# A change to a kernel

A Trainium2 kernel in Tile. Each change is traced through the code before it is run; then its result is given, and at the end why.

## The inputs

From the reference program:

~~~python
D_MODEL = 1024
BATCH = 1
SEQ = 512
DEPTH = 2
MLA_HEADS = 8
QK_NOPE_DIM = 64
QK_ROPE_DIM = 32
V_HEAD_DIM = 64
Q_LORA_RANK = 384
KV_LORA_RANK = 256
ROPE_THETA = 10000.0
Q_BLOCK = 128
MLA_WIDTH = MLA_HEADS * V_HEAD_DIM
POOL_WINDOWS = (2, 4, 8, 16)
POOL_GROUP_DIM = 64
POOL_WIDTH = len(POOL_WINDOWS) * POOL_GROUP_DIM
SG_HEADS = 4
SG_HEAD_DIM = 64
SG_WIDTH = SG_HEADS * SG_HEAD_DIM
SG_CHUNK = 128
D_MIX = MLA_WIDTH + POOL_WIDTH + SG_WIDTH
IN_COLS = Q_LORA_RANK + KV_LORA_RANK + QK_ROPE_DIM + POOL_WIDTH + 2 * SG_WIDTH
D_FF = -(-(8 * D_MODEL) // (3 * 256)) * 256
EPS = 1e-6
GRID_W = 64
CTX_LEN = 256
N_EVEN = (DEPTH + 1) // 2
N_ODD = DEPTH // 2
H_A = 4
DK_A = 128
DV_A = 128
H_B = 4
DK_B = 64
DV_B = 128
CONV_W = 3
CHUNK = 32
MIX_W = H_A * DV_A + H_B * DV_B
N_HEADS_C = 8
N_KV_C = 2
GROUP_C = N_HEADS_C // N_KV_C
HEAD_DIM = 128
AXIS_DIM = HEAD_DIM // 2
D_QKV_C = (N_HEADS_C + 2 * N_KV_C) * HEAD_DIM
D_FF_2 = ((8 * D_MODEL // 3 + 255) // 256) * 256
def setup_inputs(seed=0):
    out = dict(first_inputs(seed))
    for name, value in second_inputs(seed + 1).items():
        if name != "x":
            out[name + "_2"] = value
    return out
def setup_inputs(seed=0):
    import zlib
    import numpy as np
    out = dict(_drawn_inputs(seed))
    spreads = {}
    factors = {'q_norm': 8.0,
     'kv_norm': 6.834,
     'norm_g_2': 2.742,
     'hgrn_lb_2': 4.798,
     'ab_out_g_2': 8.0,
     'attn_qk_g_2': 8.0}
    for name, (base, spread) in spreads.items():
        noise = np.random.default_rng([zlib.crc32(name.encode()), seed]).standard_normal(out[name].shape)
        drawn = base * np.exp(spread * noise) if base else spread * noise
        out[name] = __import__('jax').numpy.asarray(drawn.astype(out[name].dtype))
    for name, factor in factors.items():
        out[name] = (out[name] * factor).astype(out[name].dtype)
    return out
~~~

## The kernel

This version passes the check below. Parts that the changes do not touch are left out, as marked.

~~~python
from contextlib import ExitStack
import numpy as np
import concourse.bass as bass
import concourse.tile as tile
from concourse import mybir
F32 = mybir.dt.float32
F32R = mybir.dt.float32r
I32 = mybir.dt.int32
AF = mybir.ActivationFunctionType
ALU = mybir.AluOpType
AX = mybir.AxisListType
PSUM = bass.MemoryType.PSUM
P = 128
S = 512
SC = 256
T2 = S + SC
KD = 8
NF = 22
# ... lines 19 to 25 stand in the diff
    kt = w.shape[0] // P
    wz = np.concatenate([w, np.zeros((w.shape[0], 1), w.dtype)], axis=1)
    out = []
    for c in cols:
        b = wz[:, np.asarray(c)].reshape(kt, P, -1).transpose(1, 0, 2)
        out.append(b.reshape(-1))
    return out
def _rng(a, n=P):
    return list(range(a, a + n))
def _down(w):
    out, f = [], 0
    for g in GROUPS:
        b = w[f * P:(f + g) * P].reshape(g, P, KD, P)
        for d in range(0, KD, 2):
            out.append(b[:, :, d:d + 2].transpose(1, 2, 0, 3).reshape(-1))
# ... lines 41 to 43 left out
class _Units:
    def __init__(self, src):
        self.src, self.at, self.parts = src, 0, []
    def add(self, key, arrs):
        for n, b in enumerate(arrs):
            OFF[(self.src, key, n)] = self.at
            self.at += b.size
            self.parts.append(b.reshape(-1))
    def array(self):
        return np.concatenate(self.parts)
def _ffn(w, l, wg, wu, wd):
# ... lines 55 to 58 left out
    for n, grp in enumerate(GROUPS):
        for _ in range(grp):
# ... lines 61 to 63 left out
def _pack_first(i):
# ... lines 65 to 67 left out
    w = _Units("w1")
    for l in range(2):
        wi = i["w_in"][l]
        t1, t2 = _rng(640, 16), _rng(656, 16)
        w.add(("kv", l), _units(wi, [_rng(384), _rng(512)]))
# ... lines 73 to 79 left out
        for h in range(8):
            b = h * 96
            hc.append(_rng(b, 64) + _rng(b + 64, 16) + _rng(b + 80, 16) + _rng(b + 80, 16) + _rng(b + 64, 16))
# ... lines 83 to 88 left out
        w.add(("sgv", l), list(wi[:, 1184:1440].reshape(2, 4, P, 256).transpose(0, 2, 1, 3)))
        w.add(("o", l), _units(i["w_o"][l], [_rng(d * P) for d in range(8)]))
        _ffn(w, l, i["w_gate"][l], i["w_up"][l], i["w_down"][l])
    a["w1"] = w.array()
# ... lines 93 to 105 left out
    v.append(_cols(i["final_norm"]))
# ... lines 107 to 109 left out
V1 = dict(mix=0, q=8, kv=11, pool=13, sg=15, ffn=17)
NV1 = 25
def _pack_second(i):
# ... lines 113 to 150 left out
    a["vec2"] = np.concatenate(v, axis=1)
    return a
V2 = dict(c=0, adab=16, ng=112, conv=176, gb=188, lb=189, og=213, qk=221)
NV2 = 223
def _constants():
# ... lines 156 to 165 left out
    for j in range(2):
        rows = np.zeros((P, S), np.float32)
        for k in range(2):
            wdw = (2, 4, 8, 16)[2 * j + k]
            lo = np.clip(t - wdw // 2, 0, S)
            hi = np.clip(t + wdw - wdw // 2, 0, S)
            rows[64 * k:64 * k + 64] = 1.0 / (hi - lo).astype(np.float32)
        cnt.append(rows)
    m = np.arange(P)
    same = (m[:, None] // 32) == (m[None, :] // 32)
# ... lines 176 to 199 left out
class Body:
    def __init__(self, tc, ctx, ap):
# ... lines 202 to 204 left out
        pool = lambda name, bufs=1, **k: ctx.enter_context(tc.tile_pool(name=name, bufs=bufs, **k))
        self.pc = pool("const")
        self.pw = pool("weights")
        self.cst = self.pc.tile([P, 132], F32, tag="cst", name="cst")
        nc.sync.dma_start(self.cst, ap["cst"])
        self.ident = self.cst[:, 0:P]
# ... lines 211 to 214 left out
        self.vec2 = self.pc.tile([P, NV2], F32, tag="vec2", name="vec2")
        nc.sync.dma_start(self.vec2, ap["vec2"])
        self.epsc = self.pc.tile([P, 1], F32, tag="epsc", name="epsc")
        nc.vector.memset(self.epsc, EPS)
        self.ada = [self.pc.tile([P, 48, 2], F32, tag=f"ada{l}", name=f"ada{l}") for l in range(2)]
        self.mod = [[self.pc.tile([P, 8, 2], F32, tag=f"mod{l}{j}", name=f"mod{l}{j}") for j in range(4)] for l in range(2)]
    def nm(self, s):
        self.n += 1
        return f"{s}_{self.n}"
# ... lines 224 to 230 stand in the diff
        nc.scalar.activation(hi[:, :n], raw[:, :n], AF.Copy)
        nc.vector.tensor_tensor(lo[:, :n], raw[:, :n], hi[:, :n].bitcast(F32), ALU.subtract)
        return hi, lo
    def mm(self, out, ah, al, bh, bl, start, stop):
        t = self.nc.tensor
        t.matmul(out, ah, bh, start=start, stop=False, skip_group_check=True)
        t.matmul(out, ah, bl, start=False, stop=False, skip_group_check=True)
        t.matmul(out, al, bh, start=False, stop=stop, skip_group_check=True)
    def split(self, hi, lo, src):
        nc = self.nc
        nc.scalar.activation(hi, src, AF.Copy)
        nc.vector.tensor_tensor(lo, src, hi.bitcast(F32), ALU.subtract)
    def split_scaled(self, hi, lo, src, col):
        nc = self.nc
        nc.scalar.activation(hi, src, AF.Copy, scale=col)
        nc.vector.scalar_tensor_tensor(lo, src, col, hi.bitcast(F32), ALU.mult, ALU.subtract)
    def banks(self, n, pairs=0):
        es = ExitStack()
        self.ps = es.enter_context(self.tc.tile_pool(name=self.nm("psum"), bufs=1, space=PSUM, reuse_waits="tile"))
        self.nb, self.np2 = n, pairs
        return es
    def aux(self):
        return self.ps.tile([P, 512], F32, tag="b", bufs=self.nb, name=self.nm("b"))
    def pair(self):
        return self.ps.tile([P, 2, 512], F32, tag="p", bufs=self.np2, name=self.nm("p"))
    def mmtile(self):
        return Banks(self.aux(), self.aux())
    def rstd(self, out, v):
        nc = self.nc
        nc.scalar.activation(out, v, AF.Ln)
        nc.scalar.activation(out, out, AF.Exp, scale=-0.5)
    def load_x(self):
        for k in range(KD):
            self.nc.sync.dma_start(self.x[k], self.ap["xT"][k * P:(k + 1) * P, :])
    def feed1(self, k, gcol, h, sq, acc):
        nc = self.nc
        xs = self.x[k]
        if k == 0:
            nc.scalar.activation(acc, xs, AF.Square)
        else:
            t = sq.tile([P, S], F32, tag="sq", bufs=2, name=self.nm("sq"))
            nc.scalar.activation(t, xs, AF.Square)
            nc.gpsimd.tensor_tensor(acc, acc, t, ALU.add)
        if h is not None:
            self.split_scaled(h[k][0], h[k][1], xs, self.vec1[:, gcol + k:gcol + k + 1])
    def stats1(self, pool, acc):
        nc = self.nc
        ps = self.aux()
        nc.tensor.matmul(ps, self.ones, acc, start=True, stop=True)
        v = pool.tile([P, S], F32, tag="v1", bufs=1, name=self.nm("v1"))
        r = pool.tile([P, S], F32, tag="r1", bufs=1, name=self.nm("r1"))
        nc.vector.tensor_scalar(v, ps, 1.0 / 1024, EPS, ALU.mult, ALU.add)
        self.rstd(r, v)
        return v, r
    def rope_table(self, pool):
        nc = self.nc
        pt = pool
        bt = self.bt
        hp = slice(64, P)
        pi = pt.tile([P, S], I32, tag="pi", name="pi")
        a = pt.tile([P, S], F32, tag="pa", name="pa")
        k = pt.tile([P, S], F32, tag="pk", name="pk")
        u = pt.tile([P, S], F32, tag="pu", name="pu")
# ... lines 294 to 310 left out
    def mixer1(self, l, h, acc):
        nc, tc = self.nc, self.tc
        vb = l * NV1
        es = ExitStack()
        p = es.enter_context(tc.tile_pool(name=f"mix{l}", bufs=1, reuse_waits="tile"))
        T = lambda tag, bufs=1, shape=(P, S), dt=F32: p.tile(list(shape), dt, tag=tag, bufs=bufs, name=self.nm(tag))
        R = lambda tag, bufs=1, shape=(P, S): T(tag, bufs, shape, F32R)
# ... lines 318 to 325 stand in the diff
            for t in range(4):
                nc.tensor.matmul(ps[:, 2 * t:2 * t + 2], src[0:1, t * P:(t + 1) * P], self.ones[0:1, 0:2],
                                 start=(t == 0), stop=(t == 3), skip_group_check=True)
            nc.vector.tensor_copy(dst, ps[:, 0:8:2])
        def project(key, u):
            ps = self.aux()
            wh, wl = self.wload("w1", (key, l), u)
            for k in range(KD):
# ... lines 334 to 342 stand in the diff
                hl.append((hi, lo))
                q = X()
                nc.scalar.activation(q, ps, AF.Square)
                if a is not None:
                    nc.gpsimd.tensor_tensor(q, q, a, ALU.add)
                a = q
            return hl, a
        def lora_norm(name, a, n):
            pst = self.aux()
            nc.tensor.matmul(pst, self.ones, a, start=True, stop=True)
            rr = T(f"{name}r")
            nc.vector.scalar_tensor_tensor(rr, pst, 1.0 / n, v1, ALU.mult, ALU.add)
# ... lines 355 to 361 stand in the diff
        kr, kr2 = X(), X()
        nc.vector.tensor_tensor(kr[64:96], ps[64:96], tr[64:96], ALU.mult)
        nc.vector.tensor_tensor(kr2[64:96], ps[96:128], tr[96:128], ALU.mult)
# ... lines 365 to 371 stand in the diff
        column(rc[:, 4:8], r)
        wv = self.wload("w1", ("uv", l))
        vh, vl = R("vh", 1, (P, 4, S)), R("vl", 1, (P, 4, S))
        for t in range(4):
            ps = self.aux()
            ts = slice(t * P, (t + 1) * P)
            for k in range(2):
# ... lines 379 to 385 stand in the diff
            self.wkq = wk
            ps = self.aux()
            for k in range(2):
                c = slice(k * P, k * P + P)
                self.mm(ps, wk[0][:, c], wk[1][:, c], ckv[k][0], ckv[k][1], k == 0, k == 1)
            for hh in range(2):
                kh, kl = R("kTh", 3), R("kTl", 3)
                for o in (64, 96):
                    nc.sync.dma_start(kh[o:o + 32].bitcast(F32), krh[64:96].bitcast(F32))
                    nc.sync.dma_start(kl[o:o + 32].bitcast(F32), krl[64:96].bitcast(F32))
                kt = X()[0:64]
                q = slice(64 * hh, 64 * hh + 64)
                nc.vector.tensor_tensor(kt, ps[q], rkv[q], ALU.mult)
                self.split(kh[0:64], kl[0:64], kt)
                kT[2 * j + hh] = (kh, kl)
        def qprep(h_):
            wq = self.wkq
            ps = self.aux()
            for k in range(3):
                o = 256 + (h_ % 2) * 384 + k * P
                c = slice(o, o + P)
                self.mm(ps, wq[0][:, c], wq[1][:, c], cq[k][0], cq[k][1], k == 0, k == 2)
            qt = X()
            nc.vector.tensor_tensor(qt, ps, tq, ALU.mult)
# ... lines 410 to 442 stand in the diff
            dps = []
            for j in range(2):
                ps = project("pool", j)
                z, s2, s4, d = X(W), X(W), X(W), X()
                nc.vector.memset(z[:, 0:8], 0.0)
                nc.vector.memset(z[:, 8 + S:], 0.0)
                nc.vector.tensor_tensor(z[:, 8:8 + S], ps, r, ALU.mult)
                nc.sync.dma_start(d, self.ap["cnt"][:, j * S:(j + 1) * S])
                g = nc.gpsimd
                g.tensor_tensor(s2[:, 1:W], z[:, 0:W - 1], z[:, 1:W], ALU.add)
                g.tensor_tensor(s4[:, 2:W - 1], s2[:, 1:W - 2], s2[:, 3:W], ALU.add)
                if j == 1:
                    g.tensor_tensor(s2[:, 4:W - 3], s4[:, 2:W - 5], s4[:, 6:W - 1], ALU.add)
                    g.tensor_tensor(s4[64:P, 8:W - 8], s2[64:P, 4:W - 12], s2[64:P, 12:W - 4], ALU.add)
                g.tensor_tensor(d[0:64], s2[0:64, 8:8 + S], d[0:64], ALU.mult)
                g.tensor_tensor(d[64:P], s4[64:P, 8:8 + S], d[64:P], ALU.mult)
                g.tensor_tensor(d, d, z[:, 8:8 + S], ALU.subtract)
                dps.append(d)
            return sm, dps
        def pooling_out(sm, dps):
            for j in range(2):
                ps = self.aux()
                nc.tensor.matmul(ps, sm[:, j * P:(j + 1) * P], dps[j], start=True, stop=True)
                self.split_scaled(h[4 + j][0], h[4 + j][1], ps, vcol("pool", j))
        def gating():
            us = []
            for j in range(2):
                ps = project("sgu", j)
                u = X()
                nc.vector.tensor_tensor(u, ps, r, ALU.mult)
                us.append(u)
            ws = [self.wload("w1", ("sgv", l), n) for n in range(2)]
            vt = [X().rearrange("p (t d) -> p t d", d=256) for _ in range(2)]
            for t in range(4):
                ps = self.aux()[:, :256]
                ts = slice(t * P, (t + 1) * P)
                for k in range(KD):
                    wh, wl = ws[k // 4]
                    c = slice((k % 4) * 256, (k % 4) * 256 + 256)
                    self.mm(ps, h[k][0][:, ts], h[k][1][:, ts], wh[:, c], wl[:, c], k == 0, k == KD - 1)
                nc.scalar.activation(vt[t // 2][:, t % 2, :], ps, AF.Gelu_apprx_tanh, scale=rc[:, 4 + t:5 + t])
            for u in us:
                nc.scalar.activation(u, u, AF.Gelu_apprx_tanh)
            vr = T("sgr", 1, (P, 16))
            for t in range(2):
                q = X()
                nc.gpsimd.tensor_tensor(q.rearrange("p (t d) -> p t d", d=256), vt[t], vt[t], ALU.mult)
                nc.vector.tensor_reduce(vr[:, 8 * t:8 * t + 8], q.rearrange("p (g d) -> p g d", d=64), AX.X, ALU.add)
            nc.vector.tensor_scalar(vr, vr, 1.0 / 64, EPS, ALU.mult, ALU.add)
            self.rstd(vr, vr)
            for t in range(2):
                v = vt[t].rearrange("p t (g d) -> p (t g) d", d=64)
                nc.vector.tensor_tensor(v, v, vr[:, 8 * t:8 * t + 8].unsqueeze(2).to_broadcast([P, 8, 64]), ALU.mult)
            return us, vt
        def gating_out(us, vt):
            sm = T("wsp", 1, (P, 4 * P))
            nc.sync.dma_start(sm, self.ap["sm1"][:, l * 768 + 256:(l + 1) * 768])
            bs = T("bs", 1, (P, 2, P))
            for g in range(4):
                o = (l * 4 + g) * P
                nc.sync.dma_start(bs[64 * (g % 2):64 * (g % 2) + 64, g // 2, :],
                                  self.ap["bs"][:, o:o + P].partition_broadcast(64).rearrange("q o s -> q (o s)"))
            for j in range(2):
                ps = self.aux()
                for g in (2 * j, 2 * j + 1):
                    o = 64 * (g % 2)
                    for c in range(4):
                        nc.tensor.matmul(ps[o:o + 64, c * P:(c + 1) * P], vt[c // 2][:, c % 2, g * 64:(g + 1) * 64],
                                         sm[:, g * P:(g + 1) * P], start=(c == 0), stop=(c == 3), skip_group_check=True)
                m = X()
                nc.vector.scalar_tensor_tensor(m.rearrange("p (c q) -> p c q", c=4), ps.rearrange("p (c q) -> p c q", c=4),
                                               vcol("sg", j), bs[:, j, :].unsqueeze(1).to_broadcast([P, 4, P]),
                                               ALU.mult, ALU.add)
# ... lines 516 to 573 stand in the diff
                    wh, wl = self.wload("w1", ("d", l, gi), d // 2, 2 * g * P)
                for k in range(g):
# ... lines 576 to 583 stand in the diff
        eb = ExitStack()
        pb = eb.enter_context(tc.tile_pool(name="blk1", bufs=1, side="right"))
        self.x = [pb.tile([P, S], F32, tag=f"x{k}", name=f"x{k}") for k in range(KD)]
        self.bt = pb.tile([P, S], F32, tag="bt", name="bt")
        acc = pb.tile([P, S], F32, tag="acc", name="acc")
        ea = ExitStack()
        pa = ea.enter_context(tc.tile_pool(name="ha", bufs=1))
        ha = [(pa.tile([P, S], F32R, tag=f"hah{k}", name=f"hah{k}"), pa.tile([P, S], F32R, tag=f"hal{k}", name=f"hal{k}"))
              for k in range(KD)]
        es = ExitStack()
        p0 = es.enter_context(tc.tile_pool(name="start", bufs=1))
        for k in range(KD):
            nc.sync.dma_start(self.x[k], self.ap["xT"][k * P:(k + 1) * P, :])
            self.feed1(k, V1["mix"], ha, p0, acc)
# ... lines 598 to 600 left out
        for l in range(2):
            vb = l * NV1
            mix = self.mixer1(l, ha, acc)
            ef = ExitStack()
            pf = ef.enter_context(tc.tile_pool(name=f"ffn{l}", bufs=1, reuse_waits="tile", side="right"))
            hb = [(pf.tile([P, S], F32R, tag=f"hbh{k}", name=f"hbh{k}"), pf.tile([P, S], F32R, tag=f"hbl{k}", name=f"hbl{k}"))
                  for k in range(KD)]
            self.out1(l, mix, lambda k: self.feed1(k, vb + V1["ffn"], hb, pf, acc))
            if l == 0:
                feed = lambda k: self.feed1(k, NV1 + V1["mix"], ha, pf, acc)
            else:
                ea.close()
                self.second_begin()
                feed = lambda k: self.feed1(k, 0, None, pf, acc)
            self.ffn1(pf, hb, acc, feed, l)
            if l == 0:
                ef.close()
        self.second(pf, acc, ef, eb, eps)
    def ada_setup(self, p):
# ... lines 620 to 646 stand in the diff
        for n, m in ((0, 1), (1, 2), (2, 4), (3, 5)):
            o = V2["ng"] + (l * 4 + n) * 8
            g = self.vec2[:, o:o + 8].unsqueeze(2).to_broadcast([P, 8, 2])
            src = a[:, m * 8:m * 8 + 8, :]
            if n in (0, 2):
                nc.vector.scalar_tensor_tensor(self.mod[l][n], src, 1.0, g, ALU.add, ALU.mult)
            else:
                nc.vector.tensor_tensor(self.mod[l][n], src, g, ALU.mult)
    def shift2(self, l, m):
        sh = self.ada[l][:, m * 8:m * 8 + 8, :]
        self.split(self.hh[:, :, SC:SC + 2], self.hl[:, :, SC:SC + 2], sh)
    def feed2(self, k, xs, l, n, acc, tmp=None):
        nc = self.nc
        for s, x in xs.items():
            o, w, ho = ((SC, S, SC + 2), (0, SC, 0))[s]
            if k == 0:
                nc.scalar.activation(acc[:, o:o + w], x, AF.Square)
            else:
                t = (tmp or self.T)()
                nc.scalar.activation(t[:, :w], x, AF.Square)
                nc.gpsimd.tensor_tensor(acc[:, o:o + w], acc[:, o:o + w], t[:, :w], ALU.add)
            self.split_scaled(self.hh[:, k, ho:ho + w], self.hl[:, k, ho:ho + w], x, self.mod[l][n][:, k, s:s + 1])
    def stats2(self, acc, o, w, div=1024):
        nc = self.nc
        for a in range(o, o + w, 256):
            ps = self.aux()
            nc.tensor.matmul(ps[:, :256], self.ones, acc[:, a:a + 256], start=True, stop=True)
            nc.scalar.activation(acc[:, a:a + 256], ps[:, :256], AF.Ln, scale=1.0 / div, bias=self.epsc)
        nc.scalar.activation(acc[:, o:o + w], acc[:, o:o + w], AF.Exp, scale=-0.5)
    SEG = ((0, SC + 2), (SC + 2, S))
    SEGL = ((SC, SC + 2), (2 * SC + 2, SC))
    def proj2(self, seg, key, u=0):
        nc = self.nc
        ps = self.mmtile()
        wh, wl = self.wload("w2", key, u)
        self.mm2(ps, wh, wl, 0, [(self.hh[:, k, :], self.hl[:, k, :]) for k in range(KD)], seg)
        return ps
    def mm2(self, ps, wh, wl, off, xs, seg):
        t = self.nc.tensor
        n = len(xs)
        for k, (xh, xl) in enumerate(xs):
            s = slice(off + k * P, off + (k + 1) * P)
            for w, x, st, en in ((wh, xh, k == 0, False), (wh, xl, False, False), (wl, xh, False, k == n - 1)):
                for b, (o, w_) in enumerate(seg):
                    t.matmul(ps[:, b, :w_], w[:, s], x[:, o:o + w_], start=st, stop=en, skip_group_check=True)
    def T(self, dt=F32):
        return self.ar.tile([P, self.width], dt, tag="t", bufs=self.nslots, name=self.nm("t"))
    def small(self, n):
        return self.ar.tile([P, n], F32, tag=f"small{n}", bufs=6, name=self.nm("sml"))
    def scaled(self, out, ps, r, bias=True):
# ... lines 697 to 707 left out
    def tokens(self, out, src, eng):
        nc = self.nc
        for a, n in ((0, 2), (2, 4)):
            pt = self.aux()
            for t in range(n):
                nc.tensor.transpose(pt[:, t * P:(t + 1) * P], src[:, (a + t) * P:(a + t + 1) * P], self.ident)
            o = out[:, a:a + n, :]
            v = pt[:, :n * P].rearrange("p (t e) -> p t e", e=P)
# ... lines 716 to 719 left out
    def mixer_ab(self, r):
        nc = self.nc
        T = self.T
        c2 = lambda n, k: self.vec2[:, V2[n] + k:V2[n] + k + 1]
        lbv = self.vec2[:, V2["lb"]:V2["lb"] + 24].rearrange("p (d n h) -> p d n h", d=2, n=3)
# ... lines 725 to 737 left out
        ps = self.proj2(self.SEG, "bg")
# ... lines 739 to 751 left out
        nc.scalar.activation(ab, ab, AF.Exp, scale=-1.0)
        nc.scalar.activation(ab, ab, AF.Ln, bias=self.ones[G, 0:1])
# ... lines 754 to 794 left out
        nc.scalar.activation(em, em, AF.Exp, scale=-1.0)
# ... lines 796 to 803 left out
        pt = self.aux()
# ... lines 805 to 833 left out
        def hgrn_in(h):
# ... lines 835 to 855 left out
            for d in range(2):
# ... lines 857 to 862 left out
                mid, last = ((15, 31), (16, 0))[d]
# ... lines 864 to 882 left out
                kt = T()[:, :T2].rearrange("p (t e) -> p t e", e=P)
# ... lines 884 to 888 left out
        def hgrn_core(h, v, res):
# ... lines 890 to 894 left out
            for d in range(2):
                q, k, kt, al = res[d]
                m = amask[d][:, :T2].rearrange("p (t e) -> p t e", e=P)
                for a, n in ((0, 2), (2, 4)):
                    ps = self.aux()
                    for t in range(n):
                        c = slice((a + t) * P, (a + t + 1) * P)
                        nc.tensor.matmul(ps[:, t * P:(t + 1) * P], k[:, c], q[:, c], start=(t == 0), stop=(t == n - 1),
                                         skip_group_check=True)
# ... lines 904 to 907 left out
            R = [None, None]
            po = [None, None]
            for i in range(6):
                for d in range(2):
                    q, k, kt, al = res[d]
# ... lines 913 to 959 left out
        def mlstm_pair(j):
            kt = T()[:, :T2].rearrange("p (t e) -> p t e", e=P)
# ... lines 962 to 974 left out
        def mlstm_head(h, kt, qw, dec):
            j, hh = h // 2, h % 2
# ... lines 977 to 1004 left out
            po = [None, None]
# ... lines 1006 to 1050 left out
        def finish(h, o):
            sq = T()[:, :T2].rearrange("p (t e) -> p t e", e=P)
# ... lines 1053 to 1058 left out
            hi, lo = T(F32R), T(F32R)
            for a, n in ((0, 2), (2, 4)):
                pt = self.aux()
# ... lines 1062 to 1069 left out
        mix = []
        for h in range(4):
            gate(h)
            if h % 2 == 0:
                pr = mlstm_pair(h // 2)
# ... lines 1075 to 1109 left out
    def out2(self, key, mix, seg, o, w, acc):
        nc = self.nc
        ys = []
        for d in range(KD):
            ps = self.mmtile()
            wh, wl = self.wload("w2", key, d)
# ... lines 1116 to 1124 left out
    def ffn2(self, l, r, seg, lat, acc):
# ... lines 1126 to 1136 left out
        fi = 0
        for gi, g in enumerate(GROUPS):
            hid = []
            for f in range(g):
# ... lines 1141 to 1153 left out
                hi, lo = self.T(F32R), self.T(F32R)
# ... lines 1155 to 1161 left out
            for d in range(0, KD, 2):
                wh, wl = self.wload("w2", ("d", l, gi), d // 2, 2 * g * P)
# ... lines 1164 to 1178 left out
    def mixer_c(self, r):
        nc = self.nc
        T = self.T
# ... lines 1182 to 1186 left out
        def headnorm(z, zb, w, n):
            sq = T()
# ... lines 1189 to 1203 left out
        ks = []
        for n in range(2):
# ... lines 1206 to 1210 left out
            hi, lo = tile_(f"kh{n}", T2, 1, F32R), tile_(f"kl{n}", T2, 1, F32R)
            self.split(hi, lo, z)
            ks.append((hi, lo))
        vs = []
        for n in range(2):
# ... lines 1216 to 1218 left out
            hi, lo = tile_(f"vh{n}", T2, 1, F32R), tile_(f"vl{n}", T2, 1, F32R)
            for a, m in ((0, 2), (2, 4)):
                pt = self.aux()
                for t in range(m):
                    nc.tensor.transpose(pt[:, t * P:(t + 1) * P], z[:, (a + t) * P:(a + t + 1) * P], self.ident)
                c = slice(a * P, (a + m) * P)
                self.split(hi[:, c], lo[:, c], pt[:, :m * P])
            vs.append((hi, lo))
        qs = []
        for h in range(8):
            ps = self.proj2(self.SEGL, "cq", h)
# ... lines 1230 to 1237 left out
            hi, lo = T(F32R), T(F32R)
            self.split(hi, lo, z)
            qs.append((hi, lo))
        scale = float(P ** -0.5)
        mix = []
        for h in range(8):
            (kh, kl), (vh, vl), (qh, ql) = ks[h // 4], vs[h // 4], qs[h]
            po = self.aux()
            for qp in range(2):
                pth, ptl = tile_("pth", 6 * 256, 2, F32R), tile_("ptl", 6 * 256, 2, F32R)
                pth, ptl = (x.rearrange("p (k q) -> p k q", q=256) for x in (pth, ptl))
                for q in range(2):
                    pss = self.pair()
                    s = slice((2 * qp + q) * P, (2 * qp + q + 1) * P)
                    for x, y, st, en in ((qh, kh, True, False), (qh, kl, False, False), (ql, kh, False, True)):
                        for b in range(2):
                            nc.tensor.matmul(pss[:, b, :384], x[:, s], y[:, b * 384:(b + 1) * 384], start=st, stop=en,
                                             skip_group_check=True)
                    sc = self.small(4)
                    nc.vector.tensor_reduce(sc[:, 0:1], pss[:, :, :384], AX.XY, ALU.max, negate=True)
                    nc.vector.tensor_scalar(sc[:, 0:1], sc[:, 0:1], scale, None, ALU.mult)
                    pr = tile_("z", T2, 3)
                    nc.scalar.activation(pr.rearrange("p (b k) -> p b k", b=2), pss[:, :, :384], AF.Exp, bias=sc[:, 0:1],
                                         scale=scale, accum_out=sc[:, 1:2])
                    nc.vector.reciprocal(sc[:, 2:3], sc[:, 1:2])
                    nc.vector.tensor_scalar(pr, pr, sc[:, 2:3], None, ALU.mult)
                    for a in (0, 3):
                        pt = self.aux()
                        for k in range(3):
                            nc.tensor.transpose(pt[:, k * P:(k + 1) * P], pr[:, (a + k) * P:(a + k + 1) * P], self.ident)
                        c = slice(q * P, (q + 1) * P)
                        self.split(pth[:, a:a + 3, c], ptl[:, a:a + 3, c], pt[:, :384].rearrange("p (k q) -> p k q", k=3))
                s = slice(qp * 256, qp * 256 + 256)
                for k in range(6):
                    c = slice(k * P, (k + 1) * P)
                    self.mm(po[:, s], vh[:, c], vl[:, c], pth[:, k, :], ptl[:, k, :], k == 0 and qp == 0, k == 5)
            hc = slice(SC + 2, T2 + 2)
            self.split(self.hh[:, h, hc], self.hl[:, h, hc], po)
            mix.append((self.hh[:, h, :], self.hl[:, h, :]))
        return mix
    def arena(self, name, slots, width=780):
        es = ExitStack()
        self.ar = es.enter_context(self.tc.tile_pool(name=name, bufs=1, reuse_waits="tile"))
# ... lines 1281 to 1283 left out
    def second_begin(self):
        nc, tc = self.nc, self.tc
        self.e2 = ExitStack()
        pb = self.e2.enter_context(tc.tile_pool(name="blk2", bufs=1, reuse_waits="tile"))
        self.dr = self.e2.enter_context(tc.tile_pool(name="dram", bufs=1, space=bass.MemoryType.DRAM))
# ... lines 1289 to 1294 stand in the diff
        for k in range(KD):
            c = p.tile([P, SC], F32, tag="cx", bufs=2, name=self.nm("cx"))
            nc.sync.dma_start(c, self.ap["ctxT"][k * P:(k + 1) * P, :])
            self.feed2(k, {1: c}, 0, 0, self.accs[0], lambda: p.tile([P, SC], F32, tag="cs", bufs=1, name=self.nm("cs")))
        self.shift2(0, 0)
        self.stats2(self.accs[0], 0, SC)
        es.close()
    def second(self, pf, acc, ef, eb, eps):
# ... lines 1303 to 1305 left out
        for i in range(4):
            t = self.dr.tile([KD, P, T2], F32, tag=f"xd{i}", name=f"xd{i}")
            spill.append((lambda k, t=t: t[k, :, SC:], lambda k, t=t: t[k, :, :SC]))
# ... lines 1309 to 1313 left out
        v, r = self.stats1(pf, acc)
        for k in range(KD):
# ... lines 1316 to 1318 left out
            self.feed2(k, {0: xs}, 0, 0, n0, lambda: pf.tile([P, S], F32, tag="sq", bufs=2, name=self.nm("sq")))
# ... lines 1320 to 1327 left out
        mix = self.mixer_ab(n0)
        y = self.out2("abo", mix, self.SEGM, 0, T2, na)
        self.post(y, na, self.mod[0][1], spill[0], spill[1], lambda k, xs: self.feed2(k, xs, 0, 2, n0))
        self.shift2(0, 3)
        norms(2)
# ... lines 1333 to 1338 stand in the diff
        norms(2)
        ea.close()
        eps.close()
        eps = self.banks(4, 2)
        ea = self.arena("mixc", 20, S)
        mix = self.mixer_c(n0)
        y = self.out2("co", mix, ((SC + 2, SC), (2 * SC + 2, SC)), SC, S, na)
# ... lines 1346 to 1364 left out
def kernel(**inputs):
    import concourse.bacc as bacc
    from concourse.bass_utils import run_bass_kernel_spmd
    arrays = pack(inputs)
    nc = bacc.Bacc("TRN2", target_bir_lowering=False, num_devices=1)
# ... lines 1370 to 1376 stand in the diff
~~~

## The check

Each version is built for the chip and then run in the instruction-level simulator with its race detector on. The run must end, and the outputs must be finite and agree with the reference within bounds. A version can fail by a data race, a semaphore race, a deadlock, NaN or inf, wrong values, a read of memory that it has not written, or a refusal by the build. The simulator fills memory that was never written with NaN and refuses most reads of bytes that still belong to an earlier tile. Tile gives a tile its slot at its first write; tiles of one tag take their slots in the order in which the code first writes them, while other ready work may be reordered; a deadlock over slots is found when the kernel is built.

## Change 1, to the kernel above

~~~diff
--- before.py
+++ after.py
@@ -19,7 +19,8 @@
 EPS = 1e-6
 WU = 1024
 GROUPS = [4, 4, 4, 4, 4, 2]
-XS = 9
+XS = 14
+RAW = 3
 def _cols(v):
     return np.ascontiguousarray(v.reshape(-1, P).T)
 def _units(w, cols):
@@ -224,7 +225,7 @@
     def wload(self, src, key, u=0, n=WU):
         nc = self.nc
         off = OFF[(src, key, u)]
-        raw = self.pw.tile([P, WU], F32, tag="raw", bufs=3, name=self.nm("raw"))
+        raw = self.pw.tile([P, WU], F32, tag="raw", bufs=RAW, name=self.nm("raw"))
         hi = self.pw.tile([P, WU], F32R, tag="whi", bufs=2, name=self.nm("whi"))
         lo = self.pw.tile([P, WU], F32R, tag="wlo", bufs=2, name=self.nm("wlo"))
         nc.sync.dma_start(raw[:, :n], self.ap[src][off:off + P * n].rearrange("(p n) -> p n", p=P))
@@ -318,8 +319,6 @@
         W = S + 16
         X = lambda n=S, dt=F32: p.tile([P, W], dt, tag="t", bufs=XS, name=self.nm("t"))[:, :n]
         vcol = lambda n, j: self.vec1[:, vb + V1[n] + j:vb + V1[n] + j + 1]
-        v1, r = self.stats1(p, acc)
-        nc.vector.tensor_scalar(v1, v1, EPS, None, ALU.mult)
         rc = T("rc", 1, (P, 8))
         def column(dst, src):
             ps = self.aux()
@@ -334,9 +333,9 @@
                 s = slice(k * P, (k + 1) * P)
                 self.mm(ps, wh[:, s], wl[:, s], h[k][0], h[k][1], k == 0, k == KD - 1)
             return ps
-        def lora(name, n):
-            hl, a = [], None
-            for j in range(n // P):
+        def lora(name, n, upto=None, hl=(), a=None):
+            hl = list(hl)
+            for j in range(len(hl), upto or n // P):
                 ps = project(name, j)
                 hi, lo = R(f"{name}h{j}"), R(f"{name}l{j}")
                 self.split_scaled(hi, lo, ps, vcol(name, j))
@@ -355,7 +354,8 @@
             self.rstd(rr, rr)
             return rr
         ckv, skv = lora("kv", 256)
-        rkv = lora_norm("kv", skv, 256)
+        v1, r = self.stats1(p, acc)
+        nc.vector.tensor_scalar(v1, v1, EPS, None, ALU.mult)
         ps = project("kr", 0)
         tr = X()
         nc.vector.tensor_tensor(tr, self.bt, r, ALU.mult)
@@ -365,7 +365,9 @@
         nc.vector.tensor_tensor(kr[64:96], kr[64:96], kr2[64:96], ALU.add)
         krh, krl = T("krh", 1, (P, S), F32R), T("krl", 1, (P, S), F32R)
         self.split(krh[64:96], krl[64:96], kr[64:96])
-        cq, sq = lora("q", 384)
+        cq, sq = lora("q", 384, 2)
+        rkv = lora_norm("kv", skv, 256)
+        cq, sq = lora("q", 384, 3, cq, sq)
         tq = lora_norm("q", sq, 384)
         nc.vector.scalar_tensor_tensor(tq, self.bt, float(96 ** -0.5), tq, ALU.mult, ALU.mult)
         column(rc[:, 0:4], rkv)
@@ -379,7 +381,6 @@
                 c = slice(k * S, (k + 1) * S)
                 self.mm(ps, ckv[k][0][:, ts], ckv[k][1][:, ts], wv[0][:, c], wv[1][:, c], k == 0, k == 1)
             self.split_scaled(vh[:, t, :], vl[:, t, :], ps, rc[:, t:t + 1])
-        mixm = [(R(f"mh{j}"), R(f"ml{j}")) for j in range(4)]
         kT, qT = {}, {}
         def kprep(j):
             wk = self.wload("w1", ("kq", l), j)
@@ -410,33 +411,44 @@
             qh, ql = R("qh", 2), R("ql", 2)
             self.split(qh, ql, qt)
             qT[h_] = (qh, ql)
-        def attend(h_):
+        def attend(h_, qp, po):
             j, hh = h_ // 2, h_ % 2
-            (qh, ql), kt = qT.pop(h_), kT.pop(h_)
-            po = self.aux()
-            for qp in range(2):
-                pth, ptl = R("pth", 2, (P, 4, 256)), R("ptl", 2, (P, 4, 256))
-                for q in range(2):
-                    pss = self.aux()
-                    s = slice((2 * qp + q) * P, (2 * qp + q + 1) * P)
-                    self.mm(pss, qh[:, s], ql[:, s], kt[0], kt[1], True, True)
-                    sc = T("smx", 6, (P, 4))
-                    nc.vector.tensor_reduce(sc[:, 0:1], pss, AX.X, ALU.max, negate=True)
-                    pr = X()
-                    nc.scalar.activation(pr, pss, AF.Exp, bias=sc[:, 0:1], accum_out=sc[:, 1:2])
-                    nc.vector.reciprocal(sc[:, 2:3], sc[:, 1:2])
-                    nc.vector.tensor_scalar(pr, pr, sc[:, 2:3], None, ALU.mult)
-                    pt = self.aux()
-                    for k in range(4):
-                        nc.tensor.transpose(pt[:, k * P:(k + 1) * P], pr[:, k * P:(k + 1) * P], self.ident)
-                    s = slice(q * P, (q + 1) * P)
-                    self.split(pth[:, :, s], ptl[:, :, s], pt.rearrange("p (k q) -> p k q", k=4))
-                s = slice(qp * 256, qp * 256 + 256)
-                c = slice(j * P, (j + 1) * P)
+            if qp == 0:
+                if h_ < 7:
+                    if h_ % 2 == 1:
+                        kprep(j + 1)
+                    qprep(h_ + 1)
+            (qh, ql), kt = qT[h_], kT[h_]
+            prs = []
+            for q in range(2):
+                pss = self.aux()
+                s = slice((2 * qp + q) * P, (2 * qp + q + 1) * P)
+                self.mm(pss, qh[:, s], ql[:, s], kt[0], kt[1], True, True)
+                sc = T("smx", 6, (P, 4))
+                nc.vector.tensor_reduce(sc[:, 0:1], pss, AX.X, ALU.max, negate=True)
+                pr = X()
+                nc.scalar.activation(pr, pss, AF.Exp, bias=sc[:, 0:1], accum_out=sc[:, 1:2])
+                nc.vector.reciprocal(sc[:, 2:3], sc[:, 1:2])
+                nc.vector.tensor_scalar(pr, pr, sc[:, 2:3], None, ALU.mult)
+                prs.append(pr)
+            yield
+            pth, ptl = R("pth", 2, (P, 4, 256)), R("ptl", 2, (P, 4, 256))
+            for q, pr in enumerate(prs):
+                pt = self.aux()
                 for k in range(4):
-                    self.mm(po[:, s], vh[:, k, c], vl[:, k, c], pth[:, k, :], ptl[:, k, :], k == 0 and qp == 0, k == 3)
-            o = slice(64 * hh, 64 * hh + 64)
-            self.split(mixm[j][0][o], mixm[j][1][o], po[o])
+                    nc.tensor.transpose(pt[:, k * P:(k + 1) * P], pr[:, k * P:(k + 1) * P], self.ident)
+                s = slice(q * P, (q + 1) * P)
+                self.split(pth[:, :, s], ptl[:, :, s], pt.rearrange("p (k q) -> p k q", k=4))
+            yield
+            if qp == 0:
+                po[h_] = self.aux()
+            s = slice(qp * 256, qp * 256 + 256)
+            c = slice(j * P, (j + 1) * P)
+            for k in range(4):
+                self.mm(po[h_][:, s], vh[:, k, c], vl[:, k, c], pth[:, k, :], ptl[:, k, :], k == 0 and qp == 0, k == 3)
+            if qp == 1:
+                o = slice(64 * hh, 64 * hh + 64)
+                self.split(h[j][0][o], h[j][1][o], po.pop(h_)[o])
         def pooling():
             sm = T("wp", 1, (P, 2 * P))
             nc.sync.dma_start(sm, self.ap["sm1"][:, l * 768:l * 768 + 256])
@@ -516,58 +528,67 @@
                 nc.gpsimd.tensor_tensor(m, m, us[j], ALU.mult)
                 self.split(h[6 + j][0], h[6 + j][1], m)
         kprep(0)
+        pl = pooling()
         qprep(0)
-        pl = gt = None
-        for n in range(8):
-            if n % 2 == 1 and n < 7:
-                kprep(n // 2 + 1)
-            if n < 7:
-                qprep(n + 1)
-            attend(n)
-            if n == 0:
-                pl = pooling()
-            if n == 2:
-                gt = gating()
-                pooling_out(*pl)
-                gating_out(*gt)
+        gt = gating()
+        po = {}
+        fill = iter([lambda: pooling_out(*pl), lambda: gating_out(*gt)])
+        live = []
+        for n in range(16 + 2):
+            if n < 16:
+                live.append(attend(n // 2, n % 2, po))
+            for g in reversed(live[-3:]):
+                next(g, None)
+            if n > 1:
+                next(fill, int)()
+            if l == 1:
+                self.ada_step(0)
         es.close()
-        return mixm + h[4:]
+        return h
     def out1(self, l, mix, feed):
         nc = self.nc
-        for d in range(KD):
-            ps = self.aux()
-            wh, wl = self.wload("w1", ("o", l), d)
-            for n, k in enumerate((4, 5, 6, 7, 0, 1, 2, 3)):
-                s = slice(k * P, (k + 1) * P)
-                self.mm(ps, wh[:, s], wl[:, s], mix[k][0], mix[k][1], n == 0, n == KD - 1)
-            nc.vector.tensor_tensor(self.x[d], self.x[d], ps, ALU.add)
-            feed(d)
+        for d in range(0, KD, 2):
+            ps = [self.aux(), self.aux()]
+            ws = [self.wload("w1", ("o", l), d + i) for i in range(2)]
+            for ks in ((4, 5, 6, 7, 0, 1, 2), (3,)):
+                for i in range(2):
+                    for k in ks:
+                        s = slice(k * P, (k + 1) * P)
+                        self.mm(ps[i], ws[i][0][:, s], ws[i][1][:, s], mix[k][0], mix[k][1], k == 4, k == 3)
+            for i in range(2):
+                nc.vector.tensor_tensor(self.x[d + i], self.x[d + i], ps[i], ALU.add)
+                feed(d + i)
     def ffn1(self, p, h, acc, feed, l):
         nc = self.nc
-        v1, r = self.stats1(p, acc)
         T = lambda tag, bufs: p.tile([P, S], F32, tag=tag, bufs=bufs, name=self.nm(tag))
-        fi = 0
+        R = lambda tag: p.tile([P, S], F32R, tag=tag, bufs=8, name=self.nm(tag))
+        hid = []
+        r = None
+        def unit(f):
+            nonlocal r
+            ps = [self.aux(), self.aux()]
+            for i in range(2):
+                wh, wl = self.wload("w1", ("f", l, f), i)
+                for k in range(KD):
+                    s = slice(k * P, (k + 1) * P)
+                    self.mm(ps[i], wh[:, s], wl[:, s], h[k][0], h[k][1], k == 0, k == KD - 1)
+            if f == 0:
+                r = self.stats1(p, acc)[1]
+            a, b = T("fa", 2), T("fb", 2)
+            nc.vector.tensor_tensor(a, ps[0], r, ALU.mult)
+            nc.scalar.activation(a, a, AF.Silu)
+            nc.vector.tensor_tensor(b, ps[1], r, ALU.mult)
+            nc.vector.tensor_tensor(b, a, b, ALU.mult)
+            hi, lo = R("hidh"), R("hidl")
+            self.split(hi, lo, b)
+            hid.append((hi, lo))
+            self.ada_step(l, 2)
+        f = 0
         for gi, g in enumerate(GROUPS):
-            hid = []
-            for f in range(g):
-                ps = [self.aux(), self.aux()]
-                for i in range(2):
-                    wh, wl = self.wload("w1", ("f", l, fi), i)
-                    for k in range(KD):
-                        s = slice(k * P, (k + 1) * P)
-                        self.mm(ps[i], wh[:, s], wl[:, s], h[k][0], h[k][1], k == 0, k == KD - 1)
-                fi += 1
-                a, b = T("fa", 2), T("fb", 2)
-                nc.vector.tensor_tensor(a, ps[0], r, ALU.mult)
-                nc.scalar.activation(a, a, AF.Silu)
-                nc.vector.tensor_tensor(b, ps[1], r, ALU.mult)
-                nc.vector.tensor_tensor(b, a, b, ALU.mult)
-                hi = p.tile([P, S], F32R, tag="hidh", bufs=8, name=self.nm("hidh"))
-                lo = p.tile([P, S], F32R, tag="hidl", bufs=8, name=self.nm("hidl"))
-                self.split(hi, lo, b)
-                hid.append((hi, lo))
-            if l == 0:
-                self.ada_part(p, gi // 3, gi % 3)
+            last = gi == len(GROUPS) - 1
+            while len(hid) < g + (not last):
+                unit(f)
+                f += 1
             for d in range(KD):
                 ps = self.aux()
                 if d % 2 == 0:
@@ -576,8 +597,9 @@
                     s = slice(((d % 2) * g + k) * P, ((d % 2) * g + k + 1) * P)
                     self.mm(ps, wh[:, s], wl[:, s], hid[k][0], hid[k][1], k == 0, k == g - 1)
                 nc.vector.tensor_tensor(self.x[d], self.x[d], ps, ALU.add)
-                if gi == len(GROUPS) - 1:
+                if last:
                     feed(d)
+            del hid[:g]
     def run(self):
         nc, tc = self.nc, self.tc
         eps = self.banks(8)
@@ -620,27 +642,36 @@
         nc = self.nc
         self.sc = self.pc.tile([P, 8, 32], F32, tag="adasc", name="adasc")
         nc.vector.memset(self.sc, 0.0)
+        self.adag = [self.ada_steps(l) for l in range(2)]
         nc.scalar.activation(self.sc[:, :, 0:2], self.vec2[:, 0:16].rearrange("p (k s) -> p k s", s=2), AF.Silu)
-    def ada_part(self, p, l, q):
-        nc = self.nc
-        ps = self.aux()
-        for k in range(KD):
-            raw = p.tile([P, 2048], F32, tag="adaw", bufs=2, name=self.nm("adaw"))
-            nc.sync.dma_start(raw, self.ap["ada"][(l * 8 + k) * P:(l * 8 + k + 1) * P, q * 2048:(q + 1) * 2048])
-            for j in range(4):
-                nc.tensor.matmul(ps[32 * j:32 * j + 32, :], self.sc[:, k, :], raw[:, j * 512:(j + 1) * 512],
-                                 start=(k == 0), stop=(k == KD - 1), skip_group_check=True)
-        row = p.tile([P, 512], F32, tag="adar", bufs=1, name=self.nm("adar"))
-        nc.vector.tensor_copy(row, ps)
-        pt = self.aux()
-        for i in range(4):
-            nc.tensor.transpose(pt[:, i * P:(i + 1) * P], row[:, i * P:(i + 1) * P], self.ident)
-        ptv = pt.rearrange("p (i j s) -> p j i s", i=4, j=4)
-        dst = self.ada[l][:, 16 * q:16 * q + 16, :].rearrange("p (j i) s -> p j i s", i=4)
-        b0 = V2["adab"] + 48 * l + 16 * q
-        bias = self.vec2[:, b0:b0 + 16].rearrange("p (j i) -> p j i", i=4)
-        for s in range(2):
-            nc.vector.tensor_tensor(dst[:, :, :, s], ptv[:, :, :, s], bias, ALU.add)
+    def ada_steps(self, l):
+        nc = self.nc
+        for q in range(6):
+            ps = self.aux()
+            for k in range(KD):
+                raw = self.pw.tile([P, WU], F32, tag="raw", bufs=RAW, name=self.nm("raw"))
+                nc.sync.dma_start(raw, self.ap["ada"][(l * 8 + k) * P:(l * 8 + k + 1) * P, q * WU:(q + 1) * WU])
+                for j in range(2):
+                    nc.tensor.matmul(ps[32 * j:32 * j + 32, :], self.sc[:, k, :], raw[:, j * 512:(j + 1) * 512],
+                                     start=(k == 0), stop=(k == KD - 1), skip_group_check=True)
+                if k < KD - 1:
+                    yield
+            row = self.pw.tile([P, WU], F32, tag="raw", bufs=RAW, name=self.nm("raw"))[0:64, :512]
+            nc.vector.tensor_copy(row, ps[0:64])
+            yield
+            pt = self.aux()
+            for i in range(4):
+                nc.tensor.transpose(pt[:, i * 64:(i + 1) * 64], row[:, i * P:(i + 1) * P], self.ident[0:64, 0:64])
+            ptv = pt[:, 0:256].rearrange("p (i j s) -> p j i s", i=4, j=2)
+            dst = self.ada[l][:, 8 * q:8 * q + 8, :].rearrange("p (j i) s -> p j i s", i=4)
+            b0 = V2["adab"] + 48 * l + 8 * q
+            bias = self.vec2[:, b0:b0 + 8].rearrange("p (j i) -> p j i", i=4)
+            for s in range(2):
+                nc.vector.tensor_tensor(dst[:, :, :, s], ptv[:, :, :, s], bias, ALU.add)
+            yield
+    def ada_step(self, l, n=1):
+        for _ in range(n):
+            next(self.adag[l], None)
     def ada_fold(self, l):
         nc = self.nc
         a = self.ada[l]
@@ -1289,6 +1320,7 @@
         self.hh = pb.tile([P, KD, T2 + 2], F32R, tag="hh", name="hh")
         self.hl = pb.tile([P, KD, T2 + 2], F32R, tag="hl", name="hl")
         self.accs = [pb.tile([P, T2], F32, tag=f"acc{i}", name=f"acc2{i}") for i in range(2)]
+        self.ada_step(0, 99)
         self.ada_fold(0)
         es = ExitStack()
         p = es.enter_context(tc.tile_pool(name="ctx0", bufs=1, reuse_waits="tile"))
@@ -1333,6 +1365,7 @@
         ea.close()
         ea = self.arena("ffn20", 36)
         y = self.ffn2(0, n0, self.SEG, False, na)
+        self.ada_step(1, 99)
         self.ada_fold(1)
         self.post(y, na, self.mod[0][3], spill[1], spill[2][:1], lambda k, xs: self.feed2(k, xs, 1, 0, n0))
         self.shift2(1, 0)
@@ -1370,7 +1403,7 @@
     ap = {n: nc.dram_tensor(n, a.shape, mybir.dt.from_np(a.dtype), kind="ExternalInput").ap()
           for n, a in arrays.items()}
     out = nc.dram_tensor(OUT[0], OUT[1], F32, kind="ExternalOutput").ap()
-    with tile.TileContext(nc, schedule_with_timeline_sim=True) as tc:
+    with tile.TileContext(nc) as tc:
         body(tc, ap, out)
     r = run_bass_kernel_spmd(nc, [arrays], core_ids=[0])
     return np.ascontiguousarray(r.results[0][OUT[0]].T).reshape(1, S, 1024)
~~~

### Trace

1. Hunks in order.
   - `XS` 9→14, new `RAW = 3`; tag `raw` keeps 3 slots.
   - `mixer1`: `stats1` moves after `lora("kv")`; `lora` can resume; `rkv` is made between q parts 2 and 3; `mixm` is gone.
   - `attend` becomes a three-stage generator per (head, half); results go to `h[j]`; `po` is a dict of banks.
   - Pooling and gating move ahead of attention; an 18-trip loop follows.
   - `out1` works in pairs with k=3 last; `ffn1` keeps one unit ahead.
   - `ada_part` becomes `ada_steps`, using tag `raw` and 64 partitions of one bank.
   - `ada_step(…, 99)` stands before each fold; the timeline scheduler option is dropped.

2. Names and order in the LoRA part. `lora` uses `vcol`, `split_scaled` and squares, never `r` or `v1`. The closure `lora_norm` reads `v1`, and its first call comes after `v1, r = self.stats1(p, acc)`. `lora("q", 384, 2)` runs j=0,1; the second call starts at `len(hl)`=2 with upto=3, so j=2, adding to `sq`. The tags `qh2`/`ql2` match the old ones. `tr` reads `r` after it exists. After `mixer1` starts, `acc` is next rewritten by `feed` in `out1`.

3. Does writing attention results into `h[0..3]` destroy an operand? Readers of all eight `h[k]` are the kv, kr, q, pool and sgu projections and the sgv matmuls. All stand before the loop. `kprep` and `qprep` read `ckv` and `cq`. The first write, `self.split(h[j][0][o], ...)`, is at n=3. `pooling_out` (n=2) and `gating_out` (n=3) write `h[4..7]`, after the same readers. Tile's dependencies order these write-after-reads.

4. The loop by hand.
   - n=0: g0 stage 1.
   - n=1: g1 stage 1, g0 stage 2.
   - n=2: g2 stage 1, g1 stage 2, g0 stage 3, then `pooling_out`. n=3 runs `gating_out`; later `next(fill, int)()` is `int()`, harmless.
   - n=9: g9, g8, g7.
   - n=16: `live[-3:]` is g13..g15: g15 stage 2, g14 stage 3, g13 exhausted (default None). n=17: g15 stage 3.
   Each generator gets its three advances. `po[0]` is made at n=2 and popped at n=3. Half 0 clears the bank's bits with its first matmul; half 1 writes columns 256.. whose bits are clear, so it overwrites and then accumulates. That is the flag rule of the Trainium skill's PSUM page.

5. Slot demand in attention. Tag `qh` has 2: `qprep(2)` at n=2 needs head 0's tile, last read by g1 stage 1 at n=1. `kTh` has 3: at n=2 `kprep(1)` takes the spare slot and head 0's; at n=6 head 3 alone stays live. `pth` has 2: at n=3 g2's pair follows g0's stage 3 at n=2, while g1's is live. `smx` takes 2 of 6 per trip. Tag `t` at n=2 holds two `d`, two `u`, two `vt`, g1's two `pr`, plus two `kt`, `qt` and two new `pr`: 13 at most, within 14. Banks: two `pss`, two `pt`, `po`, `qprep`'s, `kprep`'s and one for ada make 8, and most are evacuated without needing a later bank.

6. Weight slots `whi`/`wlo` (2 each) around the moved blocks. `kprep(0)` stores `self.wkq`, whose readers run through `qprep(1)`, inside g0 stage 1. Meanwhile `pooling()` loads two units and sgu two, one at a time: the other slot serves them. Then `ws = [self.wload("w1", ("sgv", l), n) for n in range(2)]` needs two at once. Does this close a cycle? sgv unit 1 needs wkq's release, which needs `qprep(1)`'s matmuls. Those need `cq`, the loaded `wkq` and the next bank in tag order. Banks before it are the four sgv ones, whose first writes (k=0) use unit 0, already resident. No aux lies between them and `qprep(1)`. That is five of eight banks, sgu's being drained by `u` tiles that find slots. The `vt` and `qt` tiles come later and are not needed for wkq's release. So ready matmuls of `qprep(1)` can pass the blocked k=4 matmuls, wkq is released, and unit 1 gets its slot. No cycle, but it depends on reordering across the blocked group.

7. Later wkq: `kprep(1)` at n=2 follows `qprep(1)` at n=0, and no other `whi` user is in the loop. `out1` holds two units, both read to the end within the pair; start at k==4 and stop at k==3 match the order 4,5,6,7,0,1,2,3. Head 7's write into `h[3]` at n=17 precedes it.

8. `ffn1` counts: units needed before each down pass are 5, 9, 13, 17, 21, then `last` asks for `len(hid)`=2, giving 22 = NF. `del hid[:g]` leaves one. Slots: 5 live of 8. `r` is set at f==0 before its first read. Each `d` unit is used for two d values, as before.

9. Ada indices. Each q covers 1024 columns; j gives partitions 32j, i gives 128-column blocks, so the column block is 8q+4j+i, equal to `"p (j i) s"`. `row` has 64 partitions, the transposes use `ident[0:64, 0:64]`, outputs are 64 wide at i*64, total 256. Column tiles 0 and 32 are different quadrants, so `start` in one leaves the other's bits alone. Only `ps[0:64]` is read, all written.

10. Ada progress. One q takes 9 advances, 54 in all. `ffn1(0)` gives 44 = 4·9+8: stopped just after `row` is copied. `mixer1(1)` gives 18 more, finishing layer 0; `ada_step(0, 99)` before the fold is then empty. `ffn1(1)` leaves layer 1 at 44 too, its bank already drained; that PSUM pool closes only after `ada_step(1, 99)`, so the later closing cuts nothing. `row` sits in `self.pw`, which remains open, holding one of 3 `raw` slots; `wload` needs one at a time. `ada_step(1, 99)` then calls `self.aux()` on the current pool, before `ada_fold(1)`. `self.sc` is a constant; the call site of `ada_setup` is left out, but its old users also stood in ffn of layer 0.

11. Space. In `mixer1`, tag `t` grows by 5·2112 = 10560 bytes and `mixm` frees 8·2048 = 16384: smaller by 5824. `ffn1` loses `adaw` and `adar`. No growth elsewhere.

12. Weighing. Data, flags, indices and space close. The riskiest new access is the pair of sgv weight tiles while `wkq` is live; it closes by `qprep(h_ + 1)` at n=0 being ready with a free bank. If the build's scheduler could not pass the blocked group, a slot deadlock would be the failure. The forecast is a pass.

Verdict before the run: it passes the check (chance of passing: 72 in 100).

### Result

The version deadlocked.

~~~text
DeadlockException: Deadlock detected!
Tile kTh_155_934 (needed by I-936, InstDMACopy from kernel.py::395) is waiting for a slot of tag 'kTh' of pool 'mix0' (bufs=3); all of that tag's slots are held by kTh_152_924, kTh_76_513, kTh_79_523.
Tile kTl_156_935 (needed by I-937, InstDMACopy from kernel.py::396) is waiting for a slot of tag 'kTl' of pool 'mix0' (bufs=3); all of that tag's slots are held by kTl_153_925, kTl_77_514, kTl_80_524.
Tile whi_117_714 (needed by I-717, InstActivation from kernel.py::232) is waiting for a slot of tag 'whi' of pool 'weights' (bufs=2); all of that tag's slots are held by whi_114_708, whi_73_501.
Tile raw_276_1480 (needed by I-1483, InstDMACopy from kernel.py::231) is waiting for a slot of tag 'raw' of pool 'weights' (bufs=3); all of that tag's slots are held by raw_116_713, raw_148_911, raw_216_1217.
If the tiles on a line above must be live at the same time, raise bufs= for their tag or give some of them another tag.
  line 1406, in kernel: with tile.TileContext(nc) as tc:
~~~

## Trying a fix

The message's `whi_117_714` is the second `sgv` weight tile of `gating()`. The two slots are held by `whi_114_708`, `sgv` unit 0, and `whi_73_501`, the tile of `kprep(0)` kept as `self.wkq`. Its last reader is `qprep(1)`, which the change places inside the first `attend`, after `gating()`. The `sgv` matmuls from k=4 on need unit 1; with `wkq` never released, `qprep(1)` did not get past them, contrary to step 6. The `kTh`/`kTl` lines (head 3 waiting on head 0's tiles) and the `raw` line (`kprep(3)` behind `sgv` unit 1, `kprep(1)` and `kprep(2)`) follow from it. One cure is that all readers of `wkq` precede the pair. Moving `qprep(1)` does that; a third `whi`/`wlo` slot would cost 8192 bytes per partition. `out1`'s pairs start after `qprep(7)`, so they need nothing.

~~~diff
--- before.py
+++ after.py
@@ -415,5 +415,5 @@
             j, hh = h_ // 2, h_ % 2
             if qp == 0:
-                if h_ < 7:
+                if 0 < h_ < 7:
                     if h_ % 2 == 1:
                         kprep(j + 1)
@@ -531,4 +531,5 @@
         pl = pooling()
         qprep(0)
+        qprep(1)
         gt = gating()
         po = {}
~~~

`wkq` is now released before `sgv` unit 1 asks for its slot, without reordering. Tags `qh` and `ql` hold heads 0 and 1, exactly 2, and `qprep(2)` still comes after head 0's last read at n=1. Each head is prepared once, and `qt` is short-lived. Counts in code order stay within 3 `kTh`, 14 `t` and 8 banks. The remaining risk is a second fault in the ada steps or left-out lines; a pass is more likely. Chance of passing: 80 in 100.

The patched version passed the check.

The run confirms that placing `qprep(1)` before `gating()` ends the deadlock, and the patched version was not run on a chip. It does not show why the scheduler left the matmuls of `qprep(1)` unordered. The patch cures the fault. It gives up preparing head 1 beside head 0's first attention stage and holds head 1's `qh` and `ql` tiles through `gating()`. Another place to mend is `gating()`, written before `kprep(0)`; that order was not run.

## Why change 1 failed

The deciding rule comes from the tag's slot count and PE's order: `body` runs everything under `tc.manual_schedule(engines={mybir.EngineType.PE})`, so PE issues its matmuls as written; three weight tiles live together in that written order need three slots, and `whi` and `wlo` have `bufs=2` each. Other ready work may be reordered, but not on PE here: under `manual_schedule` the matmuls of `qprep(1)` cannot pass the blocked k=4 matmuls. Before the change, `gating()` ran at n=2, after `qprep(3)` had given the last read of the pair that `kprep(1)` loaded, so no kept pair overlapped the two `sgv` loads.

On a chip. The build stops while the instructions are being ordered, so no program exists and nothing reaches a chip.

The trace in hindsight. Step 6 went wrong. It found the exact three-way demand, then closed it with "So ready matmuls of `qprep(1)` can pass the blocked k=4 matmuls". That other ready work may be reordered was applied to PE, whose order `manual_schedule` fixes. Step 12 made the forecast of a pass rest on the same assumption, while naming the same pair as the riskiest access.

Step 5's bounds hold: tag `t` fits within 14, and `kTh` suffices once head 0 finishes. The patched version passed with those counts unchanged. The 5824 bytes of step 11 and the 44 advances of step 10 also recount correctly.

To carry over. When weight-using blocks are moved, list in code order every tile of the tag still awaiting a reader, the tiles that the block itself holds together included, and compare the total with `bufs`. If it fits only because a reader written later is ordered ahead of blocked matmuls, and `manual_schedule` lists their engine, count it as a slot deadlock.
